# A change to a kernel

A Trainium2 kernel in raw Bass. Each change is traced through the code before it is run; then its result is given, and at the end why.

## The inputs

From the reference program:

~~~python
D_MODEL = 1024
BATCH = 1
SEQ = 256
DEPTH = 2
CHUNK = 64
NORM_EPS = 1e-6
ROPE_BASE = 10000.0
RET_HEADS = 4
RET_DK = 128
RET_DV = 128
RET_QK_W = RET_HEADS * RET_DK
RET_W = RET_HEADS * RET_DV
RET_GN_EPS = 1e-5
RWKV_HEAD = 64
RWKV_HEADS = 8
RWKV_W = RWKV_HEADS * RWKV_HEAD
RWKV_DECAY_LORA = 64
RWKV_AAA_LORA = 64
RWKV_GATE_LORA = 160
RWKV_GN_EPS = 64e-5
RWKV_SPLITS = (RWKV_W, 2 * RWKV_W, 3 * RWKV_W, 3 * RWKV_W + RWKV_DECAY_LORA, 3 * RWKV_W + RWKV_DECAY_LORA + RWKV_AAA_LORA)
RWKV_COLS = 3 * RWKV_W + RWKV_DECAY_LORA + RWKV_AAA_LORA + RWKV_GATE_LORA
MLA_HEADS = 8
MLA_Q_LORA = 256
MLA_KV_LORA = 128
MLA_NOPE = 64
MLA_ROPE = 32
MLA_V = 64
MLA_W = MLA_HEADS * MLA_V
Q_BLOCK = 128
N_BRANCH = 3
BRANCH_W = 512
IN_SIZES = (RET_QK_W, RET_QK_W, RET_W, RET_W, RWKV_COLS, MLA_Q_LORA, MLA_KV_LORA + MLA_ROPE, N_BRANCH * D_MODEL)
IN_SPLITS = tuple(np.cumsum(IN_SIZES)[:-1].tolist())
IN_COLS = sum(IN_SIZES)
D_FF = 2816
N_EXPERTS = 8
TOP_K = 2
~~~

The reference program's inputs, by name, type and shape:

~~~text
x: float32 [1, 256, 1024]
positions: int32 [1, 256]
attn_norm: float32 [2, 1024]
w_in: float32 [2, 1024, 7360]
rwkv_mu: float32 [2, 1824]
rwkv_w0: float32 [2, 512]
rwkv_w2: float32 [2, 64, 512]
rwkv_a0: float32 [2, 512]
rwkv_a2: float32 [2, 64, 512]
rwkv_g2: float32 [2, 160, 512]
rwkv_k_k: float32 [2, 512]
rwkv_k_a: float32 [2, 512]
rwkv_r_k: float32 [2, 8, 64]
rwkv_lnx_w: float32 [2, 512]
mla_q_norm: float32 [2, 256]
mla_w_qb: float32 [2, 256, 768]
mla_kv_norm: float32 [2, 128]
mla_w_kvb: float32 [2, 128, 1024]
w_branch: float32 [2, 3, 512, 1024]
w_o: float32 [2, 1024, 1024]
ffn_norm: float32 [2, 1024]
ffn_w_gate: float32 [1, 1024, 2816]
ffn_w_up: float32 [1, 1024, 2816]
ffn_w_down: float32 [1, 2816, 1024]
moe_router: float32 [1, 1024, 8]
moe_w_gate: float32 [1, 8, 1024, 3584]
moe_w_up: float32 [1, 8, 1024, 3584]
moe_w_down: float32 [1, 8, 3584, 1024]
final_norm: float32 [1024]
~~~

## The kernel

This version passes the check below. Parts that the changes do not touch are left out, as marked.

~~~python
import numpy as np
import concourse.bass as bass
from concourse import mybir
F32 = mybir.dt.float32
I32 = mybir.dt.int32
ALU = mybir.AluOpType
ACT = mybir.ActivationFunctionType
AX = mybir.AxisListType
P = 128
SEQ, D, DEPTH, CHUNK = 256, 1024, 2, 64
T = SEQ // P
KD = D // P
# ... lines 13 to 16 left out
NOPE, ROPE, QK = 64, 32, 96
MLAC = 256 + 160
DFF, NE, FE = 2816, 8, 3584
# ... lines 20 to 22 left out
BANKS = 8
# ... lines 24 to 32 left out
def constants():
# ... lines 34 to 41 left out
    sc, tc = s % CHUNK, np.arange(CHUNK)[None, :]
# ... lines 43 to 66 left out
    c["experts"] = np.tile(np.arange(NE, dtype=np.float64), (P, 1))
    c["earlier"] = np.tile((np.arange(NE)[None, :] < np.arange(NE)[:, None]).reshape(1, -1), (P, 1))
# ... lines 69 to 74 left out
CONST_AT, CONST = constants()
# ... lines 76 to 80 left out
VEC_COLS = RWCOLS + 6 * W
# ... lines 82 to 105 left out
def layer_jobs(l):
    A, V = "act", "vec"
# ... lines 108 to 153 left out
    else:
        out += [("router", V), ("rank", V)]
    return [(f"{n}.{l}", e) for n, e in out]
def moe_jobs():
# ... lines 158 to 168 stand in the diff
def place_jobs():
    bank_of, before, last = {}, {}, {b: -1 for b in range(BANKS)}
    for k, (name, _) in enumerate(JOBS):
        base, l = name.split(".")
        first, middle, final = (JOB_AT[f"{n}.{l}"] for n in ("mT00", "kT00", "gt11"))
        own = 4 if k < middle else 2
        allowed = range(BANKS - own, BANKS) if base in ("br001", "br201") or base.startswith("gt") else \
            range(BANKS - own) if first - 4 <= k <= final else range(BANKS)
        b = min(allowed, key=lambda i: last[i])
        bank_of[name], before[name] = b, last[b]
        last[b] = k
    return bank_of, before
BANK_OF, BEFORE = place_jobs()
PAIR = moe_jobs()
PAIR_AT = {n: i for i, (n, _) in enumerate(PAIR)}
def place_pair():
    begun = [n for n, _ in PAIR if not n.startswith("ed")]
    for k in range(2):
        at = begun.index(f"eT{k}6")
        begun[at:at] = [f"ed{k}0", f"ed{k}1"]
    bank_of = {n: (i + 2) % BANKS for i, n in enumerate(begun)}
    before = {}
    for i, n in enumerate(begun):
        older = [m for m in begun[:i] if bank_of[m] == bank_of[n]]
        before[n] = (older[-1], 0) if older else ([m for m in begun if bank_of[m] == bank_of[n]][-1], 1)
# ... lines 194 to 200 stand in the diff
SURE = NE
def freed_count(k, eng):
    return sum(e == eng for _, e in JOBS[:k + 1])
def pair_freed(k, eng):
    return sum(e == eng for _, e in PAIR[:k + 1])
class Own:
    def __init__(self, eng, name, step_sem, freed_sem):
        self.eng, self.name, self.step_sem, self.freed_sem = eng, name, step_sem, freed_sem
        self.count, self.last = {}, None
    def step(self, ins, sem=None):
        sem = sem or self.step_sem
        self.count[id(sem)] = self.count.get(id(sem), 0) + 1
        ins.then_inc(sem, 1)
        self.last = (sem, self.count[id(sem)])
    def free(self, ins, job):
        self.step(ins, self.freed_sem)
        assert JOBS[JOB_AT[job]][1] == self.name
        assert self.count[id(self.freed_sem)] == freed_count(JOB_AT[job], self.name), job
    def settle(self):
        self.eng.wait_ge(*self.last)
class Signals:
    def __init__(self, nc):
        new = nc.alloc_semaphore
# ... lines 224 to 259 left out
        self.product_ready = new("product_ready")
        self.freed_act = new("freed_act")
        self.freed_vec = new("freed_vec")
# ... lines 263 to 300 left out
        self.rwkv_done = new("rwkv_done")
        self.y_pairs_done = new("y_pairs_done")
        self.route_exp = new("route_exp")
        self.route_diff = new("route_diff")
# ... lines 305 to 310 stand in the diff
def build(nc, x, positions, all_gains, w_in, rwkv_mu, rwkv_w0, rwkv_w2, rwkv_a0, rwkv_a2, rwkv_g2, rwkv_k_k,
          rwkv_k_a, rwkv_r_k, rwkv_lnx_w, mla_w_qb, mla_w_kvb, w_branch, w_o,
          ffn_w_gate, ffn_w_up, ffn_w_down, moe_router, moe_w_gate, moe_w_up, moe_w_down, final_norm, const, out):
    at = [-(-int(nc.sbuf_base) // 64) * 64]
    def sb(name, shape, dt=F32, where=None):
        size = -(-int(np.prod(shape[1:])) * 4 // 32) * 32
        if where is None:
            where = at[0]
            at[0] += size
        return nc.alloc_sbuf_tensor_at(name, shape, dt, offset=where)
    cst = sb("cst", [P, CONST.shape[1]])
# ... lines 322 to 326 left out
    pos_i = sb("pos_i", [P, T], I32)
    pos_f = sb("pos_f", [P, T])
    stat = sb("stat", [P, 8, 16])
# ... lines 330 to 332 left out
    router = sb("router", [P, KD, NE])
# ... lines 334 to 336 left out
    hnT_at = at[0]
    hnT = sb("hnT", [P, KD, SEQ])
    hn_at = at[0]
# ... lines 340 to 345 left out
    E = at[0] + -(at[0] + VEC_COLS * 4) % even
    at[0] = E
    vec = sb("vec", [P, VEC_COLS])
# ... lines 349 to 418 left out
    X = E
    w_hi = sb("w_hi", [P, PARTS, HALF], F32R, where=X)
    w_lo = sb("w_lo", [P, PARTS, HALF], F32R, where=X + 24576)
    hn_hi = sb("hn_hi", [P, T, D], F32R, where=hn_at)
    xg_hi = sb("xg_hi", [P, 2, KD, P], F32R, where=X + 49152)
    xg_lo = sb("xg_lo", [P, 2, KD, P], F32R, where=X + 57344)
    hn_lo = sb("hn_lo", [P, T, D], F32R, where=X + 65536)
    ehT_hi = sb("ehT_hi", [P, 28, P], F32R, where=X + 73728)
    ehT_lo = sb("ehT_lo", [P, 28, P], F32R, where=X + 88064)
    sel = sb("sel", [P, T, 2 * P], F32R, where=X + 102400)
    weight = sb("weight", [P, 2, T], where=X + 104448)
    selT = sb("selT", [P, SEQ], F32R, where=X + 104576)
    ehm = sb("ehm", [P, 2, 512], where=X + 106496)
    esg = sb("esg", [P, 2, 512], where=X + 110592)
    rt = sb("rt", [P, 16, T, NE], where=X + 114688)
    it_f = sb("it_f", [1, 64], where=X + 115712)
    items = sb("items", [1, 32], I32, where=X + 115968)
    spos = sb("spos", [P, 3, T, NE], where=X + 116096)
    comb = sb("comb", [P, 3, T, NE], where=X + 116352)
# ... lines 438 to 443 stand in the diff
    assert X + 121856 <= B + 53248 + 4096
    assert B + 53248 + 4096 <= int(nc.sbuf_usable_end), (B, int(nc.sbuf_usable_end))
    def C(name, a=0, b=None):
        o, n = CONST_AT[name]
        return cst[:, o + a:o + (n if b is None else b)]
    def VEC(name, a=0, b=None):
        o, n = VEC_AT[name]
        return vec[:, o + a:o + (n if b is None else b)]
    def each(ap, n=T):
        return ap.unsqueeze(1).to_broadcast([ap.shape[0], n, ap.shape[1]])
    def wide(ap, n):
        return ap.unsqueeze(len(ap.shape)).to_broadcast(list(ap.shape) + [n])
    banks = [nc.alloc_psum_tensor(f"bank{i}", [P, 512], F32) for i in range(BANKS)]
    s = Signals(nc)
    x_loaded = [nc.alloc_semaphore(f"x{t}_loaded") for t in range(T)]
    slot_loaded = [nc.alloc_semaphore(f"slot{i}_loaded") for i in range(RING)]
    shift_loaded = [nc.alloc_semaphore(f"shift{j}_loaded") for j in range(4)]
    freed = {"act": s.freed_act, "vec": s.freed_vec}
# ... lines 462 to 467 stand in the diff
        eng.wait_ge(s.product_ready, JOB_AT[job] + 1)
        return banks[BANK_OF[job]]
    def read_out(eng, job):
        k = JOB_AT[job]
        eng.wait_ge(freed[JOBS[k][1]], freed_count(k, JOBS[k][1]))
    def used_up(n):
        kind, l, j, _ = PANELS[n]
        if kind == "ffn_down" and j < 5:
            return s.f_half_used, 12 + 2 * (j + 1)
        job = {"in": f"in{j}_1.{l}", "ffn_gate": f"fg{j}1.0", "ffn_up": f"fu{j}1.0", "ffn_down": "fd11.0",
               "lora": f"g1.{l}", "mla": f"mk11.{l}", "gate": f"gt{2 * j + 1}.{l}",
               "branch": f"br{j}11.{l}", "o": f"o{j}1.{l}"}[kind]
        return s.product_ready, JOB_AT[job] + 1
    FIRST_FFN = next(m for m, p in enumerate(PANELS) if p[0] == "ffn_gate")
    def ffn_half(q, ring=ring):
        width = FFN_COLS[q // 4] * 4 if q < 24 else FFN_COLS[(q - 24) // 2] // P * D // 2
# ... lines 484 to 488 left out
    def in_half_used(eng, l, q):
        if q % 2:
            eng.wait_ge(s.product_ready, JOB_AT[f"in{q // 2}_1.{l}"] + 1)
        else:
            eng.wait_ge(s.i_half_used, NIN // 2 * l + q // 2 + 1)
    def ffn_half_used(eng, q):
        if q < 24 and q % 2:
            eng.wait_ge(s.product_ready, JOB_AT[f"f{'gu'[q // 2 % 2]}{q // 4}1.0"] + 1)
        else:
            eng.wait_ge(s.f_half_used, q // 2 + 1 if q < 24 else q - 24 + 13)
    def g_quarter(l, n, ring=ring):
        return ring[:, PANELS.index(("gate", l, n // 4, 1)) % RING, QUARTER * (n % 4):QUARTER * (n % 4) + QUARTER]
    def g_quarter_used(eng, l, n):
        if n % 4 == 3:
            eng.wait_ge(s.product_ready, JOB_AT[f"gt{n // 4 * 2 + 1}.{l}"] + 1)
        else:
            eng.wait_ge(s.g_used, QUARTERS // 4 * 3 * l + n // 4 * 3 + n % 4 + 1)
    def g_panel_loaded(eng, l, n):
        if n % 4 == 0:
            m = PANELS.index(("gate", l, n // 4, 1))
            eng.wait_ge(slot_loaded[m % RING], panel_loaded(m))
    def k_quarter(l, n, ring=ring):
        m = PANELS.index((("branch", l, 1, 1), ("o", l, 1, 1))[n // 4])
        return ring[:, m % RING, QUARTER * (n % 4):QUARTER * (n % 4) + QUARTER], m
    def ahead(eng, job):
        eng.wait_ge(s.product_ready, len(JOBS) + AHEAD - (PAIR_AT["gx3"] - PAIR_AT[job]))
        return banks[PAIR_BANK[job]]
# ... lines 516 to 527 stand in the diff
        eng.wait_ge(freed[e], pair * PF[e] + (LOOP_FR[e] + pair_freed(k, e) - back * PF[e]))
    def half_used(q, pair, k):
        back = 0
        if q < 0:
            q, k, back = q + 2 * EP, 1 - k, 1 - k
        if q == 2 * EP - 1 or (q < 28 and q % 2):
            job = f"ed{k}1" if q >= 28 else f"e{'gu'[q // 2 % 2]}{k}{q // 4}"
            return s.product_ready, pair * NP + (len(JOBS) + AHEAD + PAIR_AT[job] + 1 - NP * back)
        n = q // 2 + 1 if q < 28 else q - 28 + 15
        return s.half_used, pair * (2 * HALVES) + (HALVES + HALVES * k + n - 2 * HALVES * back)
# ... lines 538 to 541 left out
    def factor(m, t):
        return stat[:, 0, T * m + t:T * m + t + 1]
# ... lines 544 to 546 left out
    def _(sp):
        sp.dma_start(cst[:, 0:P], const[:, 0:P]).then_inc(s.ident_loaded, 16)
        sp.dma_start(h[:, 0, :], x[0, 0:P, :]).then_inc(x_loaded[0], 16)
        for n, (kind, l, j, _) in enumerate(PANELS):
            if n == RING:
                sp.dma_start(cst[:, P:], const[:, P:]).then_inc(s.const_loaded, 16)
            if n >= RING:
                sp.wait_ge(*used_up(n - RING))
            slot = ring[:, n % RING, :]
            sem = slot_loaded[n % RING]
            def cols(w, c0, width):
                k = w.shape[0] // P
                dst = slot[:, 0:k * width].rearrange("p (c n) -> p c n", c=k)
                sp.dma_start(dst, rows(w)[:, :, c0:c0 + width]).then_inc(sem, 16)
            if n < 2:
                c0, width = IN_PANELS[j]
                for part, loaded in ((slice(0, 4), s.early_loaded[n]), (slice(4, KD), sem)):
                    sp.dma_start(slot[:, part.start * width:part.stop * width].rearrange("p (c n) -> p c n", c=4),
                                 rows(w_in[l])[:, part, c0:c0 + width]).then_inc(loaded, 16)
                    if n == 0 and part.start == 0:
                        sp.dma_start(h[:, 1, :], x[0, P:2 * P, :]).then_inc(x_loaded[1], 16)
# ... lines 568 to 571 left out
            elif kind == "lora":
                sp.dma_start(slot[0:64, 0:512], rwkv_w2[l]).then_inc(sem, 16)
                sp.dma_start(slot[64:128, 0:512], rwkv_a2[l]).then_inc(sem, 16)
                sp.dma_start(slot[:, 512:1024], rwkv_g2[l, 0:128, :]).then_inc(sem, 16)
                sp.dma_start(slot[0:32, 1024:1536], rwkv_g2[l, 128:160, :]).then_inc(sem, 16)
            elif kind == "mla":
                sp.dma_start(slot[:, 0:1536].rearrange("p (c n) -> p c n", c=2), rows(mla_w_qb[l])).then_inc(sem, 16)
                sp.dma_start(slot[:, 1536:2560], mla_w_kvb[l]).then_inc(sem, 16)
# ... lines 580 to 583 left out
            elif kind == "ffn_gate":
                cols(ffn_w_gate[0], 512 * j, FFN_COLS[j])
            elif kind == "ffn_up":
                cols(ffn_w_up[0], 512 * j, FFN_COLS[j])
            else:
                cols(ffn_w_down[0, 512 * j:512 * j + FFN_COLS[j], :], 0, D)
        def expert_panels(e, item):
            for m in range(EP):
                i = (NPAN + m) % RING
                if m < RING:
                    sp.wait_ge(*used_up(NPAN - RING + m))
                sp.wait_ge(s.lo_ready, item * (2 * EP) + (2 * RING + 2 * (m - RING + 1)))
                if m < 14:
                    w = (moe_w_gate, moe_w_up)[m % 2][0, bass.ds(e, 1), :, 512 * (m // 2):512 * (m // 2) + 512]
                    k, order = KD, "o (c p) n -> p (o c) n"
                else:
                    w = moe_w_down[0, bass.ds(e, 1), 512 * (m - 14):512 * (m - 14) + 512, :]
# ... lines 601 to 606 stand in the diff
        n_items = sp.value_load(items[0:1, 24:25], min_val=SURE, max_val=SURE + 4)
        with sp.If(n_items > SURE):
            with sp.Fori(SURE, n_items) as item:
                e = sp.value_load(items[0:1, bass.ds(item + 12, 1)], min_val=0, max_val=NE - 1)
                expert_panels(e, item)
            sp.nop()
        with sp.Else():
            sp.nop()
        for t in range(T):
            for u in range(2):
                cols = slice(512 * u, 512 * u + 512)
                sp.wait_ge(s.fin_ready, 2 * t + u + 1)
                sp.dma_start(out[0, t * P:(t + 1) * P, cols], fin[:, t, cols]).then_inc(s.out_stored, 16)
        sp.wait_ge(s.out_stored, 16 * 2 * T)
    @block.gpsimd
    def _(pool):
# ... lines 623 to 625 left out
        pool.dma_start(router[:], moe_router[0].rearrange("(c p) n -> p c n", p=P)).then_inc(s.router_loaded, 16)
        own = Own(pool, "pool", s.pool_step, None)
        G = nc.gpsimd
# ... lines 629 to 638 left out
        for l in range(DEPTH):
# ... lines 640 to 667 left out
            for t in range(T):
# ... lines 669 to 671 left out
                rotate(mq[:, t, :, 64:80], mq[:, t, :, 80:96], each(cosT[:, t, 64:80], 8),
                       each(sinT[:, t, 64:80], 8), f, s.mla_query_ready)
            for t in range(T):
                own.step(G.tensor_copy(mk[:, t, :, 64:96], each(qa[:, t, 384:416], NH)), s.mla_key_ready)
            for n in range(4, 16):
# ... lines 677 to 681 left out
                G.tensor_copy(g_hi[G_PLACE[n]][:], g_quarter(l, n)).then_inc(s.pool_g_hi_ready, 1)
            for n in range(8):
                pool.wait_ge(s.k_hi_ready, 8 * l + n + 1)
                G.tensor_tensor(k_quarter(l, n, ring_lo)[0], k_quarter(l, n)[0], k_hi[n][:].bitcast(F32),
# ... lines 686 to 691 stand in the diff
        A = nc.scalar
        first_loaded = panel_loaded(NPAN - RING) + 16
        def first_half(r):
            A.activation(w_hi[:, r, :], ring[:, NPAN % RING, HALF * r:HALF * r + HALF], ACT.Copy).then_inc(s.hi_ready, 1)
# ... lines 696 to 700 left out
        def copy_out(job, dst, cols=None, rows_=P, scale=1.0):
# ... lines 702 to 705 left out
            own.free(A.activation(dst, src, ACT.Copy, scale=scale), job)
# ... lines 707 to 709 left out
        for l in range(DEPTH):
# ... lines 711 to 882 left out
            def merged_high(t):
                own.settle()
                for u in range(2):
                    part = slice(4 * u, 4 * u + 4), slice(t * P, (t + 1) * P)
# ... lines 887 to 1007 left out
        def down_hi(bank_of):
            for u in range(2):
                A.activation(ey_hi[:, 512 * u:512 * u + 512], bank_of(u)[:], ACT.Copy).then_inc(s.ey_hi_ready, 1)
        gathered_hi(lambda job: ahead(act, job))
        act.wait_ge(s.items_ready, 1)
        last_pair = act.value_load(items[0:1, 26:27], min_val=PAIRS - 1, max_val=PAIRS + 1)
        def turn_of_two(pair, last):
            for k in range(2):
                def hi(q):
# ... lines 1017 to 1019 left out
                        before = 16 * sum(PANELS[n][3] for n in range(NPAN) if n % RING == i)
                        nth = sum((NPAN + r) % RING == i for r in range(m + 1))
                        act.wait_ge(slot_loaded[i],
                                    pair * (2 * (16 * EP // RING)) + (16 * EP // RING * k + before + 16 * nth))
# ... lines 1024 to 1030 stand in the diff
                        j = q // 4
                        if j > 1:
# ... lines 1033 to 1041 stand in the diff
                                     pair_product(act, pair, f"eT{k}{j}")[:].rearrange("p (c n) -> p c n", c=4),
# ... lines 1043 to 1058 stand in the diff
                final_freed(act, last_pair, 2 + 2 * u + t + 1)
                part = t, slice(512 * u, 512 * u + 512)
                own.step(A.activation(hn[:, part[0], part[1]], h[:, part[0], part[1]], ACT.Square, scale=D ** -0.5,
                                      accum_out=stat[:, 7, t:t + 1] if u else factor(4, t)), s.half_sum_ready)
# ... lines 1063 to 1065 left out
    def _(pe):
        M, TR = nc.tensor.matmul, nc.tensor.transpose
        ident = C("ident")
        used = [0]
        def bank(job):
            k = BEFORE[job]
            if k >= 0:
                e = JOBS[k][1]
# ... lines 1074 to 1086 left out
        def done(ins):
            ins.then_inc(s.product_ready, 1)
        def transpose_rows(job, src, t, u, blocks=False):
# ... lines 1090 to 1100 left out
        def project(job, lhs, slot, k, width, t, c0=0, row=None):
# ... lines 1102 to 1113 left out
        def keep_on(dst, n):
            for _ in range(n):
                M(dst[:, 0:128], ident, ident, start=True, stop=True)
        pe.wait_ge(s.ident_loaded, 16)
        keep_on(bank("nT00.0"), 5)
        for l in range(DEPTH):
# ... lines 1120 to 1310 left out
            for t in range(T):
# ... lines 1312 to 1470 left out
                last = [from_state(1 - e, e) for e in range(2)]
                (last[1] or last[0]).then_inc(s.product_ready, 2)
# ... lines 1473 to 1591 left out
        b = bank("router.1")
        for t in range(T):
# ... lines 1594 to 1596 left out
            for c in range(KD):
                ins = M(b[:, NE * t:NE * t + NE], hnT[:, c, t * P:(t + 1) * P], router[:, c, :], start=c == 0,
                        stop=c == KD - 1)
        done(ins)
        b = bank("rank.1")
        keep_on(b, 6)
        pe.wait_ge(s.mask_ready, 1)
        m0, m1_ = rt[:, 8, 0, :], rt[:, 8, 1, :]
        M(b[:, 0:NE], C("upto"), m0, start=True, stop=True)
        M(b[:, NE:2 * NE], C("ones"), m0, start=True, stop=False)
# ... lines 1607 to 1619 stand in the diff
                b = bank_of(f"gx{u}")
                for i in range(2):
                    n = 2 * u + i
                    for t in range(T):
                        for part in (hn_hi, hn_lo):
                            ins = M(b[:, 256 * i:256 * i + 256], part[:, t, n * P:n * P + P], sel[:, t, :],
                                    start=t == 0 and part is hn_hi, stop=t == T - 1 and part is hn_lo)
                done(ins)
        pe.wait_ge(s.hn_ready, T)
        pe.wait_ge(s.hn_lo_ready, T)
        pe.wait_ge(s.sel_ready, 1)
# ... lines 1631 to 1641 stand in the diff
                    done(ins)
        def pair_bank(pair, job):
            older, back = PAIR_BEFORE[job]
            pair_read_out(pe, pair, older, back)
            return banks[PAIR_BANK[job]]
        def three(dst, x_hi, x_lo, b, k, start, stop):
            pairs = ((x_hi, w_hi[:, b, k]), (x_hi, w_lo[:, b, k]), (x_lo, w_hi[:, b, k]))
            for n, (a, w) in enumerate(pairs):
                ins = M(dst, a, w, start=start and n == 0, stop=stop and n == 2, skip_group_check=True)
            return ins
        def turn_of_two(pair, last):
            for k in range(2):
                def half(q):
                    pe.wait_ge(s.lo_ready, pair * (4 * EP) + (2 * EP * k + 2 * RING + q + 1))
                def turn(j):
                    pair_read_out(pe, pair, f"eu{k}{j}")
                    b = pair_bank(pair, f"eT{k}{j}")
                    for c in range(4):
                        ins = TR(b[:, c * P:(c + 1) * P], ehm[:, j % 2, c * P:(c + 1) * P], ident)
                    done(ins)
                for j in range(7):
                    for g, name in enumerate(("eg", "eu")):
                        b = pair_bank(pair, f"{name}{k}{j}")
                        for r in range(2):
                            q = 4 * j + 2 * g + r
                            half(q)
                            for c in range(4):
                                x = 4 * r + c
                                if k == q // 2 == x % 2 == 0:
                                    pair_read_out(pe, pair, f"gx{x // 2}", 1)
                                ins = three(b[:], xg_hi[:, k, x, :], xg_lo[:, k, x, :], q % PARTS,
                                            slice(512 * c, 512 * c + 512), x == 0, x == KD - 1)
# ... lines 1674 to 1686 stand in the diff
                for j in range(7):
                    if j == 1:
                        turn(6)
                    pair_read_out(pe, pair, f"eT{k}{j}")
                    for r in range(2):
                        q = 28 + 2 * j + r
                        half(q)
                        for u, b in enumerate((b0, b1)):
                            for c in range(2):
                                x = 4 * j + 2 * r + c
                                ins = three(b[:], ehT_hi[:, x, :], ehT_lo[:, x, :], q % PARTS,
                                            slice(D * c + 512 * u, D * c + 512 * u + 512), x == 0, x == 27)
                            if x == 27:
                                done(ins)
                        if x < 27:
                            ins.then_inc(s.half_used, 1)
# ... lines 1703 to 1712 stand in the diff
        V = nc.vector
        step, settle, free = own.step, own.settle, own.free
        def tt(out_, a, b, op):
            return V.tensor_tensor(out_, a, b, op)
        def norm_variance(m, t):
            dve.wait_ge(s.sumsq_ready, T * m + t + 1)
            step(V.tensor_scalar(factor(m, t), factor(m, t), 1.0 / D, EPS, ALU.mult, ALU.add), s.var_ready)
# ... lines 1720 to 1722 left out
        def transposed(name, l, g, t, u, dst):
            b = product(dve, f"{name}{t}{u}.{l}")
            free(tt(dst[:, 4 * u:4 * u + 4, t * P:(t + 1) * P], b[:].rearrange("p (c n) -> p c n", c=4),
                    wide(gains[:, l, g, 4 * u:4 * u + 4], P), ALU.mult), f"{name}{t}{u}.{l}")
        def add_to_h(job, t, u):
            b = product(dve, job)
            hs = h[:, t, 512 * u:512 * u + 512]
# ... lines 1730 to 1761 left out
        for l in range(DEPTH):
# ... lines 1763 to 1901 left out
            dve.wait_ge(s.product_ready, JOB_AT[f"pc.{l}"] + 1)
# ... lines 1903 to 1915 left out
            for i in range(NH + 2):
                if i < NH:
                    b = product(dve, f"sM{i}.{l}")
                    if i > 1:
                        dve.wait_ge(s.product_ready, JOB_AT[f"pT{i - 2}.{l}"] + 1)
                    sc = float(QK) ** -0.5
# ... lines 1922 to 1952 left out
            def add_gated(n, u, t):
                gate, total = gated(n, u, t), sigs[0][:, u, t, :]
# ... lines 1955 to 1969 left out
            def merged_low(t):
                dve.wait_ge(s.k_x_hi_ready, 4 * l + 2 * t + 2)
                for u in range(2):
                    part = slice(4 * u, 4 * u + 4), slice(t * P, (t + 1) * P)
# ... lines 1974 to 2083 left out
            def merge(u, t):
                gate, total = gated(1, u, t), sigs[0][:, u, t, :]
# ... lines 2086 to 2163 left out
        R = lambda i: rt[:, i, :, :]
# ... lines 2165 to 2181 left out
        step(V.tensor_scalar(R(8), R(4), 1.5, None, ALU.is_lt), s.mask_ready)
        top = stat[:, 7, :].rearrange("p (a t) -> p a t", t=T)
        for i in range(2):
            step(V.tensor_scalar(R(2 + i), R(4), float(i), None, ALU.is_equal))
        settle()
        for i in range(2):
            step(tt(R(6 + i), R(2 + i), R(0), ALU.mult))
        settle()
        for i in range(2):
            step(V.reduce_sum(top[:, i, :], R(6 + i), AX.X))
        settle()
        step(tt(stat[:, 6, 0:2], top[:, 1, :], top[:, 0, :], ALU.subtract), s.route_diff)
        b = product(dve, "rank.1")
        step(tt(R(5), b[:, 0:T * NE].rearrange("p (t e) -> p t e", t=T), R(8), ALU.mult))
        settle()
# ... lines 2197 to 2203 stand in the diff
                    sp_ = spos[:].rearrange("p i t e -> p (i t e)")[:, bass.ds(column + NE * t, 1)]
                    ins = V.tensor_scalar(sel[:, t, P * k:P * k + P], C("slots"), sp_, None, ALU.is_equal)
            ins.then_inc(s.sel_ready, 1)
        def weigh(column):
            for t in range(T):
                cb_ = comb[:].rearrange("p i t e -> p (i t e)")[:, bass.ds(column + NE * t, 1)]
# ... lines 2210 to 2221 stand in the diff
        step(V.tensor_scalar(f[:, 40:44], f[:, 16:20], -1.0, 24.0, ALU.mult, ALU.add))
        step(V.tensor_copy(f[:, 32:40], C("experts")[0:1, :]))
        step(V.tensor_copy(f[:, 44:52], C("experts")[0:1, :]))
        step(V.tensor_scalar(f[:, 52:56], f[:, 16:20], -1.0, 8.0, ALU.mult, ALU.add))
        step(V.tensor_scalar(f[:, 57:58], f[:, 56:57], 0.5, float(PAIRS), ALU.is_gt, ALU.add))
        step(V.tensor_scalar(f[:, 58:59], f[:, 56:57], 2.5, None, ALU.is_gt))
        settle()
        step(V.tensor_scalar(f[:, 52:56], f[:, 52:56], float(NE - 1), None, ALU.min))
        step(V.tensor_scalar(f[:, 60:64], f[:, 40:44], float(3 * NE) - 0.5, float(NE), ALU.is_gt, ALU.mult))
        step(tt(f[:, 57:58], f[:, 57:58], f[:, 58:59], ALU.add))
        settle()
        step(tt(f[:, 40:44], f[:, 40:44], f[:, 60:64], ALU.add))
        step(V.tensor_scalar(f[:, 56:57], f[:, 57:58], 2.0, None, ALU.mult))
        step(V.tensor_scalar(f[:, 58:59], f[:, 57:58], -1.0, None, ALU.add))
        settle()
        step(V.tensor_copy(items[0:1, 0:27], f[:, 32:59]), s.items_ready)
        dve.wait_ge(s.hi_ready, 2)
        first_half(1)
        def gathered_lo(bank_of, n):
            for u in range(4):
                b = bank_of(f"gx{u}")
                dve.wait_ge(s.x_hi_ready, n + (u + 1))
                for i in range(2):
                    c = 2 * u + i
                    ins = V.scalar_tensor_tensor(out=xg_lo[:, :, c, :],
                                                 in0=b[:, 256 * i:256 * i + 256].rearrange("p (k n) -> p k n", k=2),
                                                 scalar=gains[:, 1, 1, c:c + 1], in1=xg_hi[:, :, c, :].bitcast(F32),
                                                 op0=ALU.mult, op1=ALU.subtract)
                ins.then_inc(s.freed_vec, 1)
        def down_out(bank_of, n):
            for u in range(2):
                cols = slice(512 * u, 512 * u + 512)
                b = bank_of(u)
                dve.wait_ge(s.ey_hi_ready, n + (u + 1))
                tt(ey_lo[:, cols], b[:], ey_hi[:, cols].bitcast(F32), ALU.subtract).then_inc(s.freed_vec, 1)
        def add_scattered(bank_of):
# ... lines 2258 to 2264 stand in the diff
        step(V.tensor_scalar(stat[:, 6, 2:4], stat[:, 6, 0:2], 1.0, None, ALU.add))
        settle()
        step(V.reciprocal(stat[:, 6, 2:4], stat[:, 6, 2:4]))
        settle()
        step(tt(stat[:, 6, 0:2], stat[:, 6, 0:2], stat[:, 6, 2:4], ALU.mult))
        settle()
        step(tt(R(2), R(2), wide(stat[:, 6, 2:4], NE), ALU.mult))
        step(tt(R(3), R(3), wide(stat[:, 6, 0:2], NE), ALU.mult))
# ... lines 2273 to 2283 stand in the diff
                    dve.wait_ge(s.hi_ready, pair * (4 * EP) + (2 * EP * k + q + 1))
                    i, o = (NPAN + q // 2) % RING, HALF * (q % 2)
                    tt(w_lo[:, q % PARTS, :], ring[:, i, o:o + HALF], w_hi[:, q % PARTS, :].bitcast(F32),
                       ALU.subtract).then_inc(s.lo_ready, 1)
# ... lines 2288 to 2307 stand in the diff
                        pair_read_out(dve, pair, f"eg{k}{j}")
                        tt(ehm[:, j % 2, :].rearrange("p (c n) -> p n c", c=4), b[:].rearrange("p (n c) -> p n c", c=4),
                           esg[:, j % 2, :].rearrange("p (n c) -> p n c", c=4), ALU.mult).then_inc(s.freed_vec, 1)
                    if q % 4 == 2 and 10 <= q <= 34:
                        j = (q - 10) // 4
                        b = pair_product(dve, pair, f"eT{k}{j}")
                        dve.wait_ge(s.x_hi_ready, pair * XH + (4 + 7 * k + j + 1))
                        tt(ehT_lo[:, 4 * j:4 * j + 4, :], b[:].rearrange("p (c n) -> p c n", c=4),
                           ehT_hi[:, 4 * j:4 * j + 4, :].bitcast(F32), ALU.subtract).then_inc(s.freed_vec, 1)
                    if q == 35 and k and not last:
                        gathered_lo(lambda job: pair_product(dve, pair, job), pair * XH + (4 + 14))
                for r in range(0 if last and k else 2):
                    dve.wait_ge(s.hi_ready, pair * (4 * EP) + (2 * EP * (k + 1) + r + 1))
                    first_half(r)
# ... lines 2322 to 2329 stand in the diff
            dve.wait_ge(s.half_sum_ready, T + t + 1)
            step(V.tensor_scalar(factor(4, t), factor(4, t), stat[:, 7, t:t + 1], EPS, ALU.add, ALU.add), s.var_ready)
        for t in range(T):
            norm_factor(4, t)
# ... lines 2334 to 2368 left out
~~~

## The check

Each version is built for the chip and then run in the instruction-level simulator with its race detector on. The run must end, and the outputs must be finite and agree with the reference within bounds. A version can fail by a data race, a semaphore race, a deadlock, NaN or inf, wrong values, a read of memory that it has not written, or a refusal by the build. The simulator fills memory that was never written with NaN and refuses most reads of bytes that still belong to an earlier tile.

## Change 1, to the kernel above

~~~diff
--- before.py
+++ after.py
@@ -158,11 +158,10 @@
     A, V = "act", "vec"
     out = []
     for k in range(2):
-        out += [(f"eg{k}0", A)] + [(f"sc{k}{u}{t}", V) for u in range(2) for t in range(T)]
-        out += [(f"csT{k}", A), (f"eu{k}0", V)]
+        out += [(f"eg{k}0", A), (f"eu{k}0", V)]
         for j in range(1, 7):
             out += [(f"eg{k}{j}", A), (f"eu{k}{j}", V), (f"eT{k}{j - 1}", V)]
-        out += [(f"eT{k}6", V)] + [(f"gx{u}", V) for u in range(4)] * k + [(f"ed{k}0", V), (f"ed{k}1", V)]
+        out += [(f"eT{k}6", V)] + [(f"gx{u}", V) for u in range(4)] * k + [(f"ed{k}0", A), (f"ed{k}1", A)]
     return out
 JOBS = layer_jobs(0) + layer_jobs(1)
 JOB_AT = {n: i for i, (n, _) in enumerate(JOBS)}
@@ -194,7 +193,7 @@
     return bank_of, before
 PAIR_BANK, PAIR_BEFORE = place_pair()
 PANELS = panels()
-AHEAD = 6
+AHEAD = 4
 PAIRS = NE // 2
 EP = 21
 HALVES = 14 + 13
@@ -305,6 +304,11 @@
         self.mask_ready = new("mask_ready")
         self.items_ready = new("items_ready")
         self.sel_ready = new("sel_ready")
+        self.zero_ready = new("zero_ready")
+        self.ey_stored = new("ey_stored")
+        self.place_ready = new("place_ready")
+        self.index_ready = new("index_ready")
+        self.back_loaded = new("back_loaded")
         self.ey_hi_ready = new("ey_hi_ready")
         self.half_sum_ready = new("half_sum_ready")
         self.fin_ready = new("fin_ready")
@@ -438,6 +442,10 @@
     fgain = sb("fgain", [P, D], where=X + 116736)
     higher = sb("higher", [P, T, NE, NE], where=X + 120832)
     equal = sb("equal", [P, T, NE, NE], where=X + 121344)
+    ey = sb("ey", [P, D], where=hnT_at)
+    ey_rows = nc.dram_tensor("ey_rows", [(SURE + 5) * P, D], F32, kind="Internal").ap()
+    place_of = sb("place_of", [P, 2 * T], I32, where=X + 121344)
+    back = [sb(f"back{j}", [P, T, D], where=w) for j, w in enumerate((hn_at, X + 65536))]
     ey_hi = sb("ey_hi", [P, D], F32R, where=hnT_at)
     ey_lo = sb("ey_lo", [P, D], F32R, where=hnT_at + 4096)
     fin = sb("fin", [P, T, D], where=X)
@@ -462,6 +470,7 @@
     FR = {e: freed_count(len(JOBS) - 1, e) for e in freed}
     NP = len(PAIR)
     PF = {e: pair_freed(NP - 1, e) for e in freed}
+    ITEM_FR = PF["act"] // 2
     LOOP_FR = {"act": FR["act"], "vec": FR["vec"] + AHEAD}
     NPAN = len(PANELS)
     def product(eng, job):
@@ -516,12 +525,12 @@
     def pair_product(eng, pair, job, back=0):
         eng.wait_ge(s.product_ready, pair * NP + (len(JOBS) + AHEAD + PAIR_AT[job] + 1 - back * NP))
         return banks[PAIR_BANK[job]]
-    def final_product(eng, last_pair, job):
-        n = PAIR_AT["ed11"] + 1 - 4 + PAIR_AT[job] if job.startswith("sc") else PAIR_AT[job] + 1 - 4
-        eng.wait_ge(s.product_ready, last_pair * NP + (len(JOBS) + AHEAD + n))
-        return banks[PAIR_BANK[job]]
+    def final_product(eng, last_pair, n, bank):
+        eng.wait_ge(s.product_ready, last_pair * NP + (len(JOBS) + AHEAD + NP - 3 - 2 + n))
+        return bank
     def final_freed(eng, last_pair, n):
-        eng.wait_ge(s.freed_vec, last_pair * PF["vec"] + (LOOP_FR["vec"] + PF["vec"] - 4 - 2 + n))
+        eng.wait_ge(s.freed_vec, last_pair * PF["vec"] + (LOOP_FR["vec"] + PF["vec"] - 4 + n))
+    SC_BANK = [banks[PAIR_BANK[f"gx{n}"]] for n in range(4)]
     def pair_read_out(eng, pair, job, back=0):
         k = PAIR_AT[job]
         e = PAIR[k][1]
@@ -601,6 +610,10 @@
                     k, order = 4, "o (p c) n -> p (o c) n"
                 sp.dma_start(ring[:, i, :].rearrange("p (c n) -> p c n", c=k),
                              w.rearrange(order, p=P)).then_inc(slot_loaded[i], 16)
+                if m == 4:
+                    sp.wait_ge(s.zero_ready, 1)
+                    sp.wait_ge(s.freed_act, item * ITEM_FR + LOOP_FR["act"])
+                    sp.dma_start(ey_rows[bass.ds(item * P, P), :], ey[:]).then_inc(s.ey_stored, 16)
         with sp.Fori(0, SURE) as item:
             expert_panels(item, item)
         sp.wait_ge(s.items_ready, 1)
@@ -686,6 +699,23 @@
                                 ALU.subtract).then_inc(s.k_lo_ready, 1)
         read_out(pool, "o11.1")
         pool.dma_start(fgain[:], final_norm.partition_broadcast(P)).then_inc(s.fgain_loaded, 16)
+        pool.wait_ge(s.product_ready, JOB_AT["router.1"] + 1)
+        G.memset(ey[:], 0.0).then_inc(s.zero_ready, 1)
+        pool.wait_ge(s.items_ready, 1)
+        last_pair = pool.value_load(items[0:1, 26:27], min_val=PAIRS - 1, max_val=PAIRS + 1)
+        pool.wait_ge(s.product_ready, last_pair * NP + (len(JOBS) + AHEAD))
+        pool.wait_ge(s.place_ready, 2)
+        pool.wait_ge(s.ey_stored, last_pair * 32 + 32)
+        chosen = rt[:, 1, 1, 0:2 * T]
+        placed = rt[:, 7, 1, 0:2 * T]
+        G.tensor_tensor(placed, chosen, chosen, ALU.max).then_inc(s.index_ready, 1)
+        pool.wait_ge(s.index_ready, 1)
+        G.tensor_copy(place_of[:], placed).then_inc(s.index_ready, 1)
+        pool.wait_ge(s.index_ready, 2)
+        for j in range(2):
+            for t in range(T):
+                pool.indirect_dma_start(back[j][:, t, :], None, ey_rows[:, :], bass.IndirectOffsetOnAxis(
+                    ap=place_of[:, T * j + t:T * j + t + 1], axis=0)).then_inc(s.back_loaded, 16)
     @block.scalar
     def _(act):
         own = Own(act, "act", s.act_step, s.freed_act)
@@ -1024,7 +1054,6 @@
                     act.wait_ge(*half_used(q - PARTS, pair, k))
                     i, o = (NPAN + q // 2) % RING, HALF * (q % 2)
                     A.activation(w_hi[:, q % PARTS, :], ring[:, i, o:o + HALF], ACT.Copy).then_inc(s.hi_ready, 1)
-                down_hi(lambda u: pair_product(act, pair, f"ed{1 - k}{u}", 1 - k))
                 for q in range(2, 2 * EP):
                     hi(q)
                     if q % 4 == 3 and q < 28:
@@ -1033,9 +1062,6 @@
                             pair_read_out(act, pair, f"eu{k}{j - 2}")
                         A.activation(esg[:, j % 2, :], pair_product(act, pair, f"eg{k}{j}")[:], ACT.Silu)\
                             .then_inc(s.freed_act, 1)
-                        if j == 0:
-                            A.activation(selT[:], pair_product(act, pair, f"csT{k}")[:, 0:SEQ], ACT.Copy)\
-                                .then_inc(s.freed_act, 1)
                     if q % 4 == 1 and 9 <= q <= 33:
                         j = (q - 9) // 4
                         A.activation(ehT_hi[:, 4 * j:4 * j + 4, :],
@@ -1043,16 +1069,24 @@
                                      ACT.Copy).then_inc(s.x_hi_ready, 1)
                     if q == 35 and k and not last:
                         gathered_hi(lambda job: pair_product(act, pair, job))
+                    if q == 35 and k and last:
+                        A.activation(selT[:], pair_product(act, pair, "gx0")[:, 0:SEQ], ACT.Copy)\
+                            .then_inc(s.freed_act, 1)
                 if not (last and k):
                     act.wait_ge(slot_loaded[NPAN % RING],
                                 pair * (2 * (16 * EP // RING)) + (16 * EP // RING * (k + 1) + first_loaded))
                     for r in range(2):
                         act.wait_ge(*half_used(2 * EP + r - PARTS, pair, k))
                         first_half(r)
+                    act.wait_ge(s.ey_stored, pair * 32 + 16 * (k + 1))
+                    for u in range(2):
+                        A.activation(ey[:, 512 * u:512 * u + 512], pair_product(act, pair, f"ed{k}{u}")[:], ACT.Copy)\
+                            .then_inc(s.freed_act, 1)
         with act.Fori(0, last_pair) as pair:
             turn_of_two(pair, False)
         turn_of_two(last_pair, True)
-        down_hi(lambda u: final_product(act, last_pair, f"ed1{u}"))
+        act.wait_ge(s.ey_stored, last_pair * 32 + 32)
+        down_hi(lambda u: final_product(act, last_pair, u + 1, banks[PAIR_BANK[f"ed1{u}"]]))
         A.activation(den[:, 0, 0:1], C("ident", 0, 1), ACT.Sqrt)
         for u in range(2):
             for t in range(T):
@@ -1607,13 +1641,10 @@
         M(b[:, NE:2 * NE], C("upto"), m1_, start=False, stop=True)
         M(b[:, 2 * NE:3 * NE], C("ones"), m0, start=True, stop=False)
         done(M(b[:, 2 * NE:3 * NE], C("ones"), m1_, start=False, stop=True))
-        assert BANK_OF["rank.1"] not in [PAIR_BANK[f"ed1{u}"] for u in range(2)]
         pe.wait_ge(s.freed_act, FR["act"])
         pe.wait_ge(s.freed_vec, FR["vec"] - 1)
         for u in range(2):
-            b = banks[PAIR_BANK[f"ed1{u}"]]
-            keep_on(b, 2)
-            done(M(b[:, 0:P], ident, ident, start=True, stop=True))
+            keep_on(banks[(BANK_OF["rank.1"] + 1 + u) % BANKS], 3)
         pe.wait_ge(s.freed_vec, FR["vec"])
         def gather(bank_of):
             for u in range(4):
@@ -1631,11 +1662,13 @@
         gather(lambda job: banks[PAIR_BANK[job]])
         pe.wait_ge(s.items_ready, 1)
         last_pair = pe.value_load(items[0:1, 26:27], min_val=PAIRS - 1, max_val=PAIRS + 1)
-        def scatter(down_freed, bank_of):
+        def scatter(last_pair):
+            for n in range(1, 4):
+                pair_bank(last_pair, f"gx{n}")
             for u in range(2):
-                down_freed(u)
+                final_freed(pe, last_pair, u + 1)
                 for t in range(T):
-                    b = bank_of(f"{u}{t}")
+                    b = SC_BANK[2 * u + t]
                     for i, part in enumerate((ey_hi, ey_lo)):
                         ins = M(b[:], selT[:, t * P:(t + 1) * P], part[:, 512 * u:512 * u + 512], start=i == 0,
                                 stop=i == 1)
@@ -1674,13 +1707,6 @@
                             if r == 0:
                                 ins.then_inc(s.half_used, 1)
                         done(ins)
-                        if j == g == 0:
-                            scatter(lambda u: pair_read_out(pe, pair, f"ed{1 - k}{u}", 1 - k),
-                                    lambda part: pair_bank(pair, f"sc{k}{part}"))
-                            b = pair_bank(pair, f"csT{k}")
-                            for t in range(T):
-                                ins = TR(b[:, t * P:(t + 1) * P], sel[:, t, P * k:P * k + P].bitcast(F32), ident)
-                            done(ins)
                     if j:
                         turn(j - 1)
                 b0, b1 = pair_bank(pair, f"ed{k}0"), pair_bank(pair, f"ed{k}1")
@@ -1703,10 +1729,15 @@
                         if q == 32 and k and not last:
                             pe.wait_ge(s.sel_ready, pair + 2)
                             gather(lambda job: pair_bank(pair, job))
+                        if q == 32 and k and last:
+                            b_ = pair_bank(pair, "gx0")
+                            for t in range(T):
+                                ins = TR(b_[:, t * P:(t + 1) * P], sel[:, t, P:2 * P].bitcast(F32), ident)
+                            done(ins)
         with nc.Fori(0, last_pair, engines=bass.OrderedEngineSet([pe.engine]), hint_back_edge=True) as pair:
             turn_of_two(pair, False)
         turn_of_two(last_pair, True)
-        scatter(lambda u: final_freed(pe, last_pair, u + 1), lambda part: banks[PAIR_BANK[f"sc0{part}"]])
+        scatter(last_pair)
     @block.vector
     def _(dve):
         own = Own(dve, "vec", s.vec_step, s.freed_vec)
@@ -2197,7 +2228,8 @@
         for i in range(3):
             step(V.tensor_scalar(spos[:, i, :, :], R(5), -1.0 - P * i, None, ALU.add))
         f = it_f[0:1, :]
-        free(V.tensor_scalar(f[:, 0:8], b[0:1, 16:24], P + 0.5, None, ALU.is_gt), "rank.1")
+        over = rt[:, 9, 0, :]
+        free(V.tensor_scalar(over, b[:, 16:24], P + 0.5, None, ALU.is_gt), "rank.1")
         def select(*columns):
             for k, column in enumerate(columns):
                 for t in range(T):
@@ -2210,12 +2242,10 @@
                 V.tensor_copy(weight[:, 0, t:t + 1], cb_)
         settle()
         select(0, 1)
-        step(V.tensor_scalar(selT[:], cst[:, 0:SEQ], 0.0, None, ALU.mult))
-        step(V.memset(weight[:], 0.0))
         step(V.tensor_scalar(f[:, 8:16], C("experts")[0:1, :], -1.0, 8.0, ALU.mult, ALU.add))
         settle()
-        step(tt(f[:, 8:16], f[:, 8:16], f[:, 0:8], ALU.mult))
-        step(V.reduce_sum(f[:, 56:57], f[:, 0:8], AX.X))
+        step(tt(f[:, 8:16], f[:, 8:16], over[0:1, :], ALU.mult))
+        step(V.reduce_sum(f[:, 56:57], over[0:1, :], AX.X))
         settle()
         step(V.max(f[:, 16:24], f[:, 8:16]))
         settle()
@@ -2258,7 +2288,7 @@
             for u in range(2):
                 for t in range(T):
                     hs = h[:, t, 512 * u:512 * u + 512]
-                    V.scalar_tensor_tensor(out=hs, in0=bank_of(f"{u}{t}")[:], scalar=weight[:, 1, t:t + 1], in1=hs,
+                    V.scalar_tensor_tensor(out=hs, in0=bank_of(2 * u + t)[:], scalar=weight[:, 0, t:t + 1], in1=hs,
                                            op0=ALU.mult, op1=ALU.add).then_inc(s.freed_vec, 1)
         gathered_lo(lambda job: ahead(dve, job), 0)
         dve.wait_ge(s.route_exp, 1)
@@ -2273,11 +2303,57 @@
         settle()
         for i in range(3):
             step(tt(comb[:, i, :, :], R(2), R(3), ALU.add))
-        settle()
-        weigh(0)
         V.tensor_copy(smax[:, 2, :], smax[:, 0, :]).then_inc(s.half_used, HALVES)
         last_pair = dve.value_load(items[0:1, 26:27], min_val=PAIRS - 1, max_val=PAIRS + 1)
         XH = 2 * 7 + 4
+        high, it_of, last_item = R(10), R(11), rt[:, 1, 0, 3:4]
+        further, total = rt[:, 9, 1, :], rt[:, 1, 0, 0:1]
+        def places(part):
+            if part == 0:
+                step(tt(higher[:, 0], C("earlier").rearrange("p (e f) -> p e f", e=NE),
+                        over.unsqueeze(1).to_broadcast([P, NE, NE]), ALU.mult))
+                step(V.reduce_sum(total, over, AX.X))
+                step(V.tensor_scalar(high, R(5), P + 0.5, None, ALU.is_gt))
+                settle()
+                step(V.reduce_sum(further, higher[:, 0], AX.X))
+                for i in range(2):
+                    step(V.tensor_scalar(rt[:, 1, 0, 1 + i:2 + i], total, 0.5 + 2.0 * i, 2.0, ALU.is_gt, ALU.mult))
+                settle()
+            elif part == 1:
+                step(V.tensor_scalar(further, further, float(SURE), None, ALU.add))
+                step(tt(last_item, rt[:, 1, 0, 1:2], rt[:, 1, 0, 2:3], ALU.add))
+                settle()
+                step(tt(further, further, C("experts"), ALU.subtract))
+                step(V.tensor_scalar(last_item, last_item, float(SURE - 1), None, ALU.add))
+                settle()
+                step(tt(it_of, high, each(further), ALU.mult))
+                settle()
+                step(tt(it_of, it_of, each(C("experts")), ALU.add))
+                settle()
+            elif part == 2:
+                step(V.tensor_scalar(R(12), it_of, last_item, None, ALU.is_equal))
+                step(tt(R(13), it_of, high, ALU.subtract))
+                settle()
+                step(V.tensor_scalar(R(12), R(12), -1.0, 1.0, ALU.mult, ALU.add))
+                step(V.scalar_tensor_tensor(out=R(13), in0=R(13), scalar=float(P), in1=R(5), op0=ALU.mult, op1=ALU.add))
+                for j in range(2):
+                    step(V.tensor_scalar(R(14 + j), R(4), float(j), None, ALU.is_equal))
+                settle()
+            else:
+                step(V.scalar_tensor_tensor(out=R(13), in0=R(13), scalar=float(P - 1), in1=R(12), op0=ALU.add,
+                                            op1=ALU.mult))
+                settle()
+                for j in range(2):
+                    step(tt(R(14 + j), R(14 + j), R(13), ALU.mult))
+                settle()
+                for j in range(2):
+                    V.reduce_sum(rt[:, 1, 1, T * j:T * j + T], R(14 + j), AX.X).then_inc(s.place_ready, 1)
+        def add_back(n):
+            j, t = divmod(n, T)
+            if n == 0:
+                dve.wait_ge(s.back_loaded, 16 * 2 * T)
+            V.scalar_tensor_tensor(out=h[:, t, :], in0=back[j][:, t, :], scalar=stat[:, 6, T * (1 - j) + t:T * (1 - j) + t + 1],
+                                   in1=h[:, t, :], op0=ALU.mult, op1=ALU.add)
         def turn_of_two(pair, last):
             for k in range(2):
                 def lo(q):
@@ -2288,20 +2364,16 @@
                 def next_column(i):
                     return dve.value_load(items[0:1, bass.ds(pair * 2 + i, 1)], min_val=0,
                                           max_val=NE * T * 2 + NE - 1)
-                down_out(lambda u: pair_product(dve, pair, f"ed{1 - k}{u}", 1 - k), pair * 4 + 2 * k)
                 for q in range(2, 2 * EP):
                     lo(q)
-                    if q == 3:
-                        add_scattered(lambda part: pair_product(dve, pair, f"sc{k}{part}"))
-                    if q == 16:
-                        V.tensor_copy(weight[:, 1, :], weight[:, 0, :])
-                    if q == 30 and not (last and k):
-                        if k:
-                            columns = [next_column(2), next_column(3)]
-                            select(*columns)
-                            weigh(columns[0])
-                        else:
-                            weigh(next_column(1))
+                    if last and not k and q in (7, 11, 15, 19):
+                        places((q - 7) // 4)
+                    if last and k and q in (23, 27, 31, 36):
+                        add_back((q - 23) // 4)
+                    if q == 30 and k and not last:
+                        select(next_column(2), next_column(3))
+                    if q == 30 and not k and last:
+                        weigh(next_column(1))
                     if q % 4 == 1 and 5 <= q <= 29:
                         j = (q - 5) // 4
                         b = pair_product(dve, pair, f"eu{k}{j}")
@@ -2322,8 +2394,8 @@
         with dve.Fori(0, last_pair) as pair:
             turn_of_two(pair, False)
         turn_of_two(last_pair, True)
-        down_out(lambda u: final_product(dve, last_pair, f"ed1{u}"), last_pair * 4 + 4)
-        add_scattered(lambda part: final_product(dve, last_pair, f"sc0{part}"))
+        down_out(lambda u: final_product(dve, last_pair, u + 1, banks[PAIR_BANK[f"ed1{u}"]]), 0)
+        add_scattered(lambda n: final_product(dve, last_pair, 3 + n, SC_BANK[n]))
         dve.wait_ge(s.fgain_loaded, 16)
         dve.wait_ge(s.lo_ready, last_pair * (4 * EP) + (4 * EP + 2 * RING))
         for t in range(T):
~~~

### Trace

1. Hunks in order.
 - `moe_jobs` drops `sc*`/`csT*`; `ed*` moves to act.
 - `AHEAD` goes 6→4; five semaphores are added.
 - New buffers: `ey` (hnT_at), DRAM `ey_rows`, `place_of` (X+121344), `back` (hn_at, X+65536).
 - `ITEM_FR`, `final_product`, `final_freed` and `SC_BANK` are new or changed.
 - SP stores `ey` at m == 4.
 - Pool zeroes `ey`, makes indices and gathers rows.
 - Act copies `ed` to `ey`; `selT` is written once.
 - PE loses the warm-up products and per-item scatter; `csT` uses the gx0 bank in the last pair.
 - DVE gets `over`, `places` and `add_back`; `weigh` moves.

2. Product counts. Each k has 7 eg, 7 eu, 7 eT and 2 ed, so 23; with 4 gx, NP = 50. PE issues eg0, eu0, eg1, eu1, eT0, …, eT5, then eT6 (at j == 1), gx at q == 32, ed0, ed1: the PAIR order. The early gather makes 4 products, matching AHEAD = 4; `ahead("gx0")` waits len(JOBS)+1. In the last pair one `csT` stands for four gx, so the pair ends at NP-3. `final_product` with n = 1, 2 gives NP-4 and NP-3, which are ed10 and ed11; n = 3..6 are the four scatters. The counts agree.

3. Freed counts. Act frees 7 eg then 2 ed per k: PF = 18, ITEM_FR = 9. DVE frees eu0 (q 5), eu1 (9), eT0 (10), …, eT6 (34), then 4 gx: PF = 32, in PAIR order. The last pair has 28 vec frees, so `final_freed` at PF-4+n hits `down_out` for n = 1, 2 and the scatter adds for 3..6. The extra act free for `selT` comes at q == 35 of the last k, after its last Silu (q 27); no later wait counts on freed_act.

4. Banks. The begun list has 50 names: ed10 at 43, ed11 at 44, eT16 at 45, gx at 46..49. With (i+2)%8, ed10 is bank 5, ed11 bank 6, gx0..3 banks 0..3. The next pair's eu01 (bank 5) follows ed10 with back 1, waiting for 17 act frees of the earlier pair; pair 0 asks for LOOP_FR-1, met. The warm-up `keep_on` uses banks other than rank's after `freed_vec` FR-1 and all act frees, so only the rank bank is still unread.

5. Does `scatter` overwrite gx0's bank while act still copies `selT` from it? It calls `pair_bank` only for gx1..3. But PE waits `final_freed(pe, last_pair, u + 1)`; DVE increments that after `ey_hi_ready`; act issues `down_hi` after the `selT` copy. The Trainium skill page on PSUM says the ScalarE queue is strict FIFO, and increments fire on completion. The existing `gathered_lo`, which signals only its second write, relies on the same engine order. This also orders `selT` itself.

6. `ey` bytes. It is 4096 bytes at hnT_at; hnT is 8192. Memset waits for the router product, the printed last reader of hnT. SP's item 0 waits `zero_ready` and freed_act FR, then stores zeros in rows 0..127. Act waits ey_stored 16 before its first copy, ending at FR+9. Item 1 waits 9+FR and stores rows 128..255. A middle item 5 waits 45+FR; act's copy of item 5 waits pair 2, k 1: 64+32 = 96 = six stores. The last pair's act waits last_pair*32+32 before `down_hi` overwrites these bytes. Only one store is ever in flight, so no ambiguous increments.

7. Can SP's new wait lock up? At m == 4 of item i it needs item i-1's output. Panels 0..4 of item i are already issued; act's copy needs only panel 0 of item i, earlier halves, and the store of item i-1. Act's `half_used(39)` and `(40)` wait for PE's work on earlier halves. No cycle. DVE at q == 23 of the last k waits for the gathers; they need the last store at m == 4, which needs k = 0's copies, and `place_ready` from q == 19 of k = 0. Both are upstream.

8. Indices. R(5) is the one-based slot. For a first-chunk token of expert e, (e*128 + R5 + 127) = (e+1)*128 + R5-1, the row where item e's output is stored by item e+1. For the second chunk, it_of = 8 + number of earlier over-experts; `V.max` over (8-e)*over lists smaller e first, the same order. Subtracting `high` removes 128, giving (it_of+1)*128 + R5-129. With 512 assignments at most three experts exceed 128, so items ≤ 12 and rows < 1664. `last_item` is 7, 9 or 11, equal to 2*pairs-1; its factor becomes 0 and row 0 is zeros. No unwritten row is read.

9. Weights. j = 0 reads stat[6, 2+t], matching R(2)'s factor; j = 1 reads stat[6, t], matching R(3)'s. The last item's weight is `weigh(next_column(1))` at q 30, k 0: items[2*last_pair+1]. The `settle()` before the removed `weigh(0)` is gone. Is `comb` ordered? The settles in `places` at q 7..19 wait later counts of the same semaphore, covering it. `over` is settled before its first read, since `free` sets `last`.

10. Do the `back` buffers overwrite live data? hn_hi and hn_lo are 8192 bytes each; back1 ends at X+73728 where `ehT_hi` begins. Pool waits last_pair*NP+len+AHEAD, past the previous pair's ed11, hence past the last gather. `hn` is rewritten by act only after `final_freed`, after DVE's adds. `place_of` lies on `equal`, whose visible role is over; its readers are left out.

11. h is updated in place at q 23, 27, 31 and 36. Between the two updates of one t, lo(24) → PE → half_used → act hi(27) → DVE's wait orders them. Pool waits its own `index_ready` between its dependent instructions and before the indirect DMAs; four DMAs share `back_loaded`, waited only at the full 64. Indirect DMA on GpSimd is the engine the skill's DMA page requires, and the operands are SBUF and DRAM. Static `settle` counts hold because the runtime loop contains no `step`.

12. Weighing: the riskiest access is the gather into `back` from `ey_rows`, closed by `pool.wait_ge(s.ey_stored, last_pair * 32 + 32)` and the product wait beside it. Next is gx0's bank reuse, closed through `ey_hi_ready`. No fault remains in the printed lines; the residual doubt lies in left-out routing lines. The forecast is that it passes.

Verdict before the run: it passes the check (chance of passing: 80 in 100).

### Result

The version was refused by the build.

~~~text
AssertionError: tensor_tensor on nc.gpsimd: max with in0 dt.float32, in1 dt.float32 and out dt.float32 has no Pool-engine datapath: with a floating-point out the Pool engine runs only pow, or add, subtract and mult on floating-point inputs (neuron-cc: NCC_IBIR766 "the Pool engine only supports pow/add/subtract/mult for float TensorTensor", or NCC_IXCG966 / NCC_IXCG083 when in0 is a 32- or 64-bit integer); use nc.vector.tensor_tensor
  line 2438, in kernel: build(nc, *args)
  line 634, in build: @block.gpsimd
  line 711, in _: G.tensor_tensor(placed, chosen, chosen, ALU.max).then_inc(s.index_ready, 1)
~~~

## Trying a fix

The message refuses a tensor_tensor on nc.gpsimd: max with two float32 inputs and a float32 out has no Pool datapath, since only pow, add, subtract and mult run there on floats. Line 711 is `G.tensor_tensor(placed, chosen, chosen, ALU.max)`, which the change added; 634 is the Pool block around it and 2438 the call of `build`. `placed` and `chosen` are four-column slices of `rt`, which is F32 by default. The maximum of a value with itself is that value, so the repair has to supply only a move of `chosen` into `placed` that Pool accepts, with the same `index_ready` increment. `G.tensor_copy`, already used in the Pool block, does that in place and needs no new handshake, unlike a move to the Vector engine. The other added Pool compute lines are a memset and a copy; none repeats the slip.

~~~diff
--- before.py
+++ after.py
@@ -709,5 +709,5 @@
         chosen = rt[:, 1, 1, 0:2 * T]
         placed = rt[:, 7, 1, 0:2 * T]
-        G.tensor_tensor(placed, chosen, chosen, ALU.max).then_inc(s.index_ready, 1)
+        G.tensor_copy(placed, chosen).then_inc(s.index_ready, 1)
         pool.wait_ge(s.index_ready, 1)
         G.tensor_copy(place_of[:], placed).then_inc(s.index_ready, 1)
~~~

The copy carries the same four row numbers without the refused operation. The waits for `index_ready` 1 and 2 stay met, and no buffer, count or byte range changes, so the patch itself brings little risk. The build stopped in the Pool block, so the scalar, PE and vector blocks are untested: `places`, the indirect DMAs, the `rt` slots with left-out readers and the final bank reuse could still hide a second fault. A pass is more likely than not. Chance of passing: 73 in 100.

The patched version passed the check.

The patched version passed, which confirms that the refused operation was the fault that stopped the build and that no second one lay behind it for the check; it was not run on a chip. The patch cures the fault and gives up no overlap and no part of the change. Copying `chosen` straight into `place_of` would be another place to mend, but no run tested that.

## Why change 1 failed

The rule is the one that the message states: which elementwise operations Pool has depends on the dtypes as well as on the operation. The Trainium skill's GPSIMD page lists elementwise add, mul and max under VectorE with speed as the reason, so the build is stricter here than that table.

On a chip. The build refuses this version, so no program exists and nothing reaches a chip.

The trace in hindsight. Step 11 stopped short. It cites the wait on `index_ready` "between its dependent instructions" and says, of the indirect DMAs, "the operands are SBUF and DRAM". That settles memory and ordering for the Pool instructions but leaves the legality of the `tensor_tensor` itself open. The line was never quoted, and its operation and dtypes were not checked, although the printed code gives both: `ALU.max`, and float32 from the default of `sb`. The printed Pool arithmetic of the passing kernel ends in `ALU.subtract`, so `max` was new on this engine among the printed lines and needed its own check.

Step 3's "no later wait counts on freed_act" is not literally so: `scatter` calls `pair_bank` for `gx2`, whose older job in that bank is `eg16`, an act job. That does no harm, because the count it waits for is reached by `eg16`'s Silu, before the extra increment. Step 12's "No fault remains in the printed lines" is false: it put the residual doubt in left-out routing lines, while the fault stood in a printed added line.

To carry over. When a change adds a `tensor_tensor` on GpSimd, check its operation together with the dtypes of inputs and output: by this build's message, a floating-point output allows only `pow`, or `add`, `subtract` and `mult` on floating-point inputs, so a float32 `max` is refused.
